# A change to a kernel

A Trainium2 kernel in Tile for eight cores. Each change is traced through the code before it is run; then its result is given, and at the end why.

## The inputs

From the reference program:

~~~python
D_MODEL = 1024
BATCH = 1
SEQ = 256
DEPTH = 1
N_HEADS = 16
HEAD_DIM = D_MODEL // N_HEADS
D_FF = ((8 * D_MODEL // 3 + 255) // 256) * 256
CONV_WIDTH = 3
N_MIXERS = 2
MOBA_BLOCK = 256
MOBA_TOPK = 3
MOBA_QCHUNK = 32
SB_QBLOCK = 128
REL_BUCKETS = 32
REL_MAX_DIST = 128
NORM_EPS = 1e-6
NEG = -1e30
kernel_name = "moba_stickbreaking_convffn_hybrid"
_drawn_inputs = setup_float32
def setup_float32(seed: int = 0) -> dict:
    key = jax.random.key(0)
    ks = jax.random.split(key, 12)
    D, F = D_MODEL, D_FF
    f32 = jnp.float32
    return {
        "x": jax.random.normal(ks[0], (BATCH, SEQ, D), f32),
        "attn_norm": 1.0 + 0.02 * jax.random.normal(ks[1], (DEPTH, D), f32),
        "w_qkv": jax.random.normal(ks[2], (DEPTH, D, 3 * D), f32) * D ** -0.5,
        "w_o": jax.random.normal(ks[3], (DEPTH, D, D), f32) * D ** -0.5,
        "rel_bias": 0.5 * jax.random.normal(ks[4], (N_HEADS, REL_BUCKETS), f32),
        "ffn_norm": 1.0 + 0.02 * jax.random.normal(ks[5], (DEPTH, D), f32),
        "w_up": jax.random.normal(ks[6], (DEPTH, D, 2 * F), f32) * D ** -0.5,
        "conv_w": jax.random.normal(ks[7], (DEPTH, CONV_WIDTH, 2 * F), f32) * CONV_WIDTH ** -0.5,
        "conv_b": 0.02 * jax.random.normal(ks[8], (DEPTH, 2 * F), f32),
        "w_down": jax.random.normal(ks[9], (DEPTH, F, D), f32) * F ** -0.5,
        "final_norm": 1.0 + 0.02 * jax.random.normal(ks[10], (D,), f32),
    }
def setup_float32(seed=0):
    import zlib
    import numpy as np
    out = dict(_drawn_inputs(seed))
    spreads = {}
    factors = {'attn_norm': 7.05, 'ffn_norm': 3.673, 'conv_b': 3.938, 'final_norm': 2.917}
    for name, (base, spread) in spreads.items():
        noise = np.random.default_rng([zlib.crc32(name.encode()), seed]).standard_normal(out[name].shape)
        drawn = base * np.exp(spread * noise) if base else spread * noise
        out[name] = __import__('jax').numpy.asarray(drawn.astype(out[name].dtype))
    for name, factor in factors.items():
        out[name] = (out[name] * factor).astype(out[name].dtype)
    return out
def setup_inputs():
    return {k: jnp.asarray(v).astype(jnp.bfloat16) for k, v in setup_float32(0).items()}
~~~

## The kernel

This version passes the check below.

~~~python
import math
import ml_dtypes
import numpy as np
import concourse.bass as bass
from concourse import mybir
BF = mybir.dt.bfloat16
F32 = mybir.dt.float32
ACT = mybir.ActivationFunctionType
ALU = mybir.AluOpType
AX = mybir.AxisListType
RG = [list(range(8))]
EPS = 1e-6
NEG = -1e30
F = 2816
FC = 352
MT = [(0, 128), (128, 128), (256, 96)]
def input_shard_spec():
    eight = ("core_a", "core_b", "hbm")
    return {
        "w_o": (None, None, eight),
        "rel_bias": (eight, None),
        "w_down": (None, eight, None),
    }
def _bucket(n):
    n = max(n, 0)
    if n < 16:
        return n
    v = 16 + int(np.float32(np.log(np.float32(n) / np.float32(16)) / np.float32(math.log(8.0))) * np.float32(16))
    return min(v, 31)
F16 = mybir.dt.float16
WOFF = 67
def _consts():
    ident = np.eye(128, dtype=np.float32)
    win = np.zeros((128, 128 + WOFF), np.float32)
    for p in range(128):
        win[p, WOFF + 4 * (p % 16)] = 1.0
    g = np.zeros((128, 128), np.float32)
    for a in range(128):
        g[a, 4 * (a // 4) : 4 * (a // 4) + 4] = 1.0
    c = np.concatenate([ident[::-1], g, win], axis=1)
    er = np.zeros((128, 15 * 128), np.float32)
    er[:, 7 * 128 : 8 * 128] = ident
    oh = np.zeros((33, 384), np.float32)
    for j in range(383):
        dist = 255 - j
        oh[_bucket(dist) if dist >= 0 else 32, j] = 1.0
    bf = ml_dtypes.bfloat16
    return ident.astype(bf), c.astype(bf), er.astype(bf), oh.astype(bf)
def kernel(tc, ins, outs):
    nc = tc.nc
    out = outs[0]
    id_np, c_np, er_np, oh_np = _consts()
    id_d = nc.inline_tensor(id_np, name="id_const")
    c_d = nc.inline_tensor(c_np, name="c_const")
    er_d = nc.inline_tensor(er_np, name="er_const")
    oh_d = nc.inline_tensor(oh_np, name="oh_const")
    scratch = nc.dram_tensor("bias_scratch", [2, 384], BF)
    ET = mybir.EngineType
    with (
        tc.sbuf_pool(name="sb", bufs=1) as sb,
        tc.psum_pool(name="ps", bufs=4) as psp,
        tc.manual_schedule(engines={ET.PE, ET.Activation, ET.SP}),
    ):
        def pr(shape, dt=F32):
            return psp.tile(shape, dt, name="bank_r", tag="r")
        def po(shape, dt=F32):
            return psp.tile(shape, dt, name="bank_o", tag="o")
        relT = sb.tile([33, 2], BF, name="relT")
        nc.vector.memset(relT[32:33, :], NEG)
        nc.scalar.dma_start(out=relT[0:32, :], in_=ins["rel_bias"].rearrange("h b -> b h"))
        xt = sb.tile([128, 2, 1024], BF, name="xt")
        xv = ins["x"][0].rearrange("(t p) d -> t p d", p=128)
        nc.sync.dma_start(out=xt[:, 0, :], in_=xv[0])
        oh = sb.tile([33, 384], BF, name="oh")
        nc.scalar.dma_start(out=oh[:], in_=oh_d[:, :])
        idt = sb.tile([128, 128], BF, name="idt")
        nc.scalar.dma_start(out=idt[:], in_=id_d[:, :])
        ident = idt[:]
        nrm = sb.tile([16, 128], BF, name="nrm")
        nc.scalar.dma_start(out=nrm[0:8, :], in_=ins["attn_norm"][0].rearrange("(k p) -> k p", p=128))
        nc.scalar.dma_start(out=nrm[8:16, :], in_=ins["ffn_norm"][0].rearrange("(k p) -> k p", p=128))
        nc.sync.dma_start(out=xt[:, 1, :], in_=xv[1])
        pid = nc.sync.partition_id()
        wq = sb.tile([128, 3, 8, 128], BF, name="wq")
        wqv = ins["w_qkv"][0].rearrange("(k p) (j n) -> p k j n", p=128, j=3)
        for j in (1, 0, 2):
            nc.sync.dma_start(out=wq[:, j], in_=wqv[:, :, j, bass.ds(pid * 128, 128)])
        cst = sb.tile([128, 256 + 128 + WOFF], BF, name="cst")
        nc.sync.dma_start(out=cst[:], in_=c_d[:, :])
        flip = cst[:, 0:128]
        gmat = cst[:, 128:256]
        win = cst[:, 256:]
        xs = sb.tile([128, 2, 128], BF, name="xs")
        nc.sync.dma_start(
            out=xs[:], in_=ins["x"][0].rearrange("(t p) d -> p t d", p=128)[:, :, bass.ds(pid * 128, 128)]
        )
        wo = sb.tile([128, 8, 128], BF, name="wo")
        nc.sync.dma_start(out=wo[:], in_=ins["w_o"][0].rearrange("(p k) n -> p k n", k=8))
        wu = sb.tile([128, 8, 2, FC], BF, name="wu")
        wuv = ins["w_up"][0].rearrange("(k p) (s f) -> p k s f", p=128, s=2)
        for kk in range(2):
            for s in range(2):
                ks = slice(4 * kk, 4 * kk + 4)
                nc.sync.dma_start(out=wu[:, ks, s, :], in_=wuv[:, ks, s, bass.ds(pid * FC, FC)])
        cw = sb.tile([8, FC], BF, name="cw")
        nc.sync.dma_start(
            out=cw[0:6, :],
            in_=ins["conv_w"][0].rearrange("j (s f) -> j s f", s=2)[:, :, bass.ds(pid * FC, FC)],
        )
        nc.sync.dma_start(
            out=cw[6:8, :], in_=ins["conv_b"][0].rearrange("(s f) -> s f", s=2)[:, bass.ds(pid * FC, FC)]
        )
        er = sb.tile([128, 1024], BF, name="er")
        nc.sync.dma_start(out=er[:], in_=er_d[:, bass.ds((7 - pid) * 128, 1024)])
        wd = sb.tile([128, 3, 1024], BF, name="wd")
        for m, (m0, ml) in enumerate(MT):
            nc.sync.dma_start(out=wd[:ml, m, :], in_=ins["w_down"][0][m0 : m0 + ml, :])
        gf = sb.tile([128, 256], BF, name="gf")
        fn = ins["final_norm"][:]
        nc.sync.dma_start(out=gf[:], in_=bass.AP(fn.tensor, 0, [[0, 32], [256, 4], [1, 256]]))
        zr = sb.tile([128, 512], BF, name="zr")
        nc.vector.memset(zr[:], 0.0)
        ones = sb.tile([128, 128], BF, name="ones")
        nc.vector.memset(ones[:], 1.0)
        def warm(n, cols=512):
            p = po([128, 512])
            for _ in range(n):
                nc.tensor.matmul(p[:, :cols], ones[:], zr[:, :cols], start=True, stop=True)
        nc.scalar.preload_act_table_set("natural_log_exp_and_others")
        onesf = sb.tile([128, 128], F32, name="onesf")
        nc.vector.memset(onesf[:], 1.0)
        epst = sb.tile([128, 1], F32, name="epst")
        nc.vector.memset(epst[:], EPS)
        vz = sb.tile([128, 2, 256], BF, name="vz")
        nc.gpsimd.memset(vz[:], 0.0)
        kz = sb.tile([128, 2, 256], F16, name="kz")
        nc.gpsimd.memset(kz[:], 0.0)
        warm(5)
        pb = pr([2, 384])
        nc.tensor.matmul(pb[:], relT[:], oh[:], start=True, stop=True)
        bv = sb.tile([2, 384], BF, name="bv")
        nc.vector.tensor_copy(bv[:], pb[:])
        nc.scalar.dma_start(out=scratch[:, :], in_=bv[:])
        band = sb.tile([128, 2, 256], BF, name="band")
        skew = bass.AP(scratch[:, :].tensor, 0, [[1, 128], [384, 2], [1, 256]])
        nc.scalar.dma_start(out=band[:], in_=skew)
        pn = pr([128, 16], BF)
        nc.tensor.transpose(pn[:], nrm[:], ident[0:16, 0:16])
        gT = sb.tile([128, 16], F32, name="gT")
        nc.vector.tensor_copy(gT[:], pn[:])
        gB = sb.tile([128, 8, 128], BF, name="gB")
        nc.gpsimd.tensor_copy(gB[:], gT[:, 0:8].unsqueeze(2).to_broadcast([128, 8, 128]))
        ssq = sb.tile([128, 2], F32, name="ssq")
        sq = sb.tile([128, 2, 1024], BF, name="sq")
        xT = sb.tile([128, 8, 256], BF, name="xT")
        for t in range(2):
            nc.scalar.activation(sq[:, t, :], xt[:, t, :], ACT.Square, accum_out=ssq[:, t : t + 1])
            px = pr([128, 8, 128], BF)
            for k in range(8):
                nc.tensor.transpose(px[:, k, :], xt[:, t, k * 128 : (k + 1) * 128], ident)
            nc.vector.tensor_copy(xT[:, 0:4, t * 128 : (t + 1) * 128], px[:, 0:4])
            nc.vector.tensor_copy(xT[:, 4:8, t * 128 : (t + 1) * 128], px[:, 4:8])
        lnm = sb.tile([128, 2], F32, name="lnm")
        rs1 = sb.tile([128, 2], F32, name="rs1")
        nc.scalar.activation(lnm[:], ssq[:], ACT.Ln, bias=epst[:], scale=1.0 / 1024)
        nc.scalar.activation(rs1[:], lnm[:], ACT.Exp, scale=-0.5)
        dgf = sb.tile([128, 2, 128], F32, name="dgf")
        for t in range(2):
            nc.vector.tensor_scalar(dgf[:, t, :], ident, rs1[:, t : t + 1], None, ALU.mult)
        wg = sb.tile([128, 3, 8, 128], F16, name="wg")
        for j in (1, 0, 2):
            nc.vector.tensor_tensor(wg[:, j], wq[:, j], gB[:], ALU.mult)
        pk = po([128, 256])
        for k in range(8):
            nc.tensor.matmul(pk[:], wg[:, 1, k], xT[:, k, :], start=k == 0, stop=k == 7)
        prb = pr([128, 256])
        for t in range(2):
            nc.tensor.matmul(prb[:, t * 128 : (t + 1) * 128], onesf[:], dgf[:, t, :], start=True, stop=True)
        rsB = sb.tile([128, 256], F32, name="rsB")
        nc.vector.tensor_copy(rsB[:], prb[:])
        for h in range(2):
            hs = slice(64 * h, 64 * h + 64)
            nc.vector.tensor_tensor(kz[hs, h, :], pk[hs, :], rsB[hs, :], ALU.mult)
        pq = po([128, 256])
        for k in range(8):
            nc.tensor.matmul(pq[:], wg[:, 0, k], xT[:, k, :], start=k == 0, stop=k == 7)
        qT = sb.tile([128, 256], F16, name="qT")
        nc.vector.scalar_tensor_tensor(qT[:], pq[:], 0.125, rsB[:], ALU.mult, ALU.mult)
        s0 = pr([128, 2, 128])
        s1 = pr([128, 2, 256])
        nc.tensor.matmul(s0[:], flip, band[:, :, 128:256], start=True, stop=False)
        nc.tensor.matmul(s1[:], flip, band[:], start=True, stop=False)
        nc.tensor.matmul(s0[:], qT[:, 0:128], kz[:, :, 0:128], start=False, stop=True)
        nc.tensor.matmul(s1[:], qT[:, 128:256], kz[:], start=False, stop=True)
        pv = po([128, 2, 128])
        for t in range(2):
            for k in range(8):
                nc.tensor.matmul(
                    pv[:, t, :], xT[:, k, t * 128 : (t + 1) * 128], wg[:, 2, k], start=k == 0, stop=k == 7
                )
        P0 = sb.tile([128, 2, 128], BF, name="P0")
        P1 = sb.tile([128, 2, 256], BF, name="P1")
        nmx = sb.tile([128, 2, 2], F32, name="nmx")
        sm = sb.tile([128, 2, 2], F32, name="sm")
        rc = sb.tile([128, 2, 2], F32, name="rc")
        sS, sP = (s0, s1), (P0, P1)
        for t in range(2):
            nc.vector.tensor_reduce(nmx[:, t, :], sS[t][:], AX.X, ALU.max, negate=True)
            for h in range(2):
                nc.scalar.activation(
                    sP[t][:, h, :], sS[t][:, h, :], ACT.Exp, bias=nmx[:, t, h : h + 1], accum_out=sm[:, t, h : h + 1]
                )
            nc.vector.reciprocal(rc[:, t, :], sm[:, t, :])
            for h in range(2):
                nc.vector.tensor_scalar(sP[t][:, h, :], sP[t][:, h, :], rc[:, t, h : h + 1], None, ALU.mult)
        for t in range(2):
            vd = vz[:, t, :]
            vdst = bass.AP(vd.tensor, vd.offset, [vd.ap[0], [192, 2], [1, 64]])
            nc.scalar.activation(vdst, pv[:, t].rearrange("p (h c) -> p h c", h=2), ACT.Copy, scale=rs1[:, t : t + 1])
        PT0 = sb.tile([128, 2, 128], BF, name="PT0")
        PT1 = sb.tile([128, 2, 2, 128], BF, name="PT1")
        oT = sb.tile([128, 256], BF, name="oT")
        p0 = pr([128, 2, 128], BF)
        for h in range(2):
            nc.tensor.transpose(p0[:, h, :], P0[:, h, :], ident)
        nc.vector.tensor_copy(PT0[:], p0[:])
        p1 = pr([128, 2, 2, 128], BF)
        for h in range(2):
            for kt in range(2):
                nc.tensor.transpose(p1[:, h, kt, :], P1[:, h, kt * 128 : (kt + 1) * 128], ident)
        o0 = po([128, 128])
        for h in range(2):
            nc.tensor.matmul(o0[:], vz[:, 0, h * 128 : h * 128 + 128], PT0[:, h, :], start=h == 0, stop=h == 1)
        nc.vector.tensor_copy(PT1[:], p1[:])
        nc.scalar.copy(oT[:, 0:128], o0[:])
        o1 = po([128, 128])
        for n, (kt, h) in enumerate([(0, 0), (0, 1), (1, 0), (1, 1)]):
            nc.tensor.matmul(o1[:], vz[:, kt, h * 128 : h * 128 + 128], PT1[:, h, kt, :], start=n == 0, stop=n == 3)
        nc.vector.tensor_copy(oT[:, 128:256], o1[:])
        og = sb.tile([128, 8, 256], BF, name="og")
        with tc.collective(replica_groups=RG, shared_outs=[og[:]], sems=1) as cc:
            inc = cc.remote_dma_broadcast_einops(
                og[:], oT[:], remote_sem=cc.sems[0], repeat="R (a k) f -> S (R a) k f", sizes={"k": 8}
            )
            cc.wait_inc(cc.sems[0], inc, acquire=[og[:]])
        cwT = sb.tile([128, 3, 8], F32, name="cwT")
        pc = pr([128, 3, 8], BF)
        for m, (m0, ml) in enumerate(MT):
            nc.tensor.transpose(pc[:ml, m, :], cw[:, m0 : m0 + ml], ident[0:8, 0:8])
        for m, (m0, ml) in enumerate(MT):
            nc.vector.tensor_copy(cwT[:ml, m, :], pc[:ml, m, :])
        for k in range(8):
            w2 = wu[:, k].rearrange("p s f -> p (s f)")
            nc.vector.tensor_scalar(w2, w2, gT[:, 8 + k : 9 + k], None, ALU.mult)
        dg = sb.tile([128, 3, 6, 128], BF, name="dg")
        for m, (m0, ml) in enumerate(MT):
            for j in range(6):
                nc.gpsimd.tensor_scalar(dg[:ml, m, j, :ml], ident[:ml, :ml], cwT[:ml, m, j : j + 1], None, ALU.mult)
        ph = pr([128, 256])
        for t in range(2):
            nc.tensor.matmul(
                ph[:, t * 128 : (t + 1) * 128], xs[:, t, :], ident, start=t == 0, stop=False, skip_group_check=True
            )
        warm(6)
        for k in range(8):
            nc.tensor.matmul(ph[:], wo[:, k, :], og[:, k, :], start=False, stop=k == 7, skip_group_check=True)
        hT = sb.tile([128, 256], BF, name="hT")
        nc.vector.tensor_copy(hT[:], ph[:])
        hg = sb.tile([128, 8, 256], BF, name="hg")
        with tc.collective(replica_groups=RG, shared_outs=[hg[:]], sems=1) as cc:
            inc = cc.remote_dma_broadcast_einops(hg[:], hT[:], remote_sem=cc.sems[0], repeat="R p f -> S p R f")
            cc.wait_inc(cc.sems[0], inc, acquire=[hg[:]])
        def perm_in(ap):
            return ap.rearrange("f (s t p) -> f t s p", s=8, t=2)
        def perm_out(ap):
            return ap.rearrange("f (t s p) -> f t s p", s=8, t=2)
        hP = sb.tile([128, 256], BF, name="hP")
        for t in range(2):
            nc.vector.tensor_copy(perm_out(hP[:])[:, t], perm_in(hT[:])[:, t])
        warm(2)
        pd = {}
        for t in range(2):
            for hf in range(2):
                p = pd[t, hf] = po([128, 512])
                nc.tensor.matmul(
                    p[:], hP[:, t * 128 : t * 128 + 128], er[:, hf * 512 : hf * 512 + 512], start=True, stop=False
                )
        hsq = sb.tile([128, 8, 256], BF, name="hsq")
        nc.vector.tensor_tensor(hsq[:, 0:4], hg[:, 0:4], hg[:, 0:4], ALU.mult)
        nc.vector.tensor_tensor(hsq[:, 4:8], hg[:, 4:8], hg[:, 4:8], ALU.mult)
        pu = {}
        def up(m, s):
            m0, ml = MT[m]
            p = pu[m, s] = pr([128, 256])
            for k in range(8):
                nc.tensor.matmul(p[:ml, :], wu[:, k, s, m0 : m0 + ml], hg[:, k, :], start=k == 0, stop=k == 7)
        uS = sb.tile([128, 6, 258], BF, name="uS")
        nc.gpsimd.memset(uS[:, :, 0:2], 0.0)
        aT = sb.tile([128, 3, 256], BF, name="aT")
        sg = sb.tile([128, 3, 256], BF, name="sg")
        rs2 = sb.tile([128, 256], F32, name="rs2")
        ln2 = sb.tile([128, 256], F32, name="ln2")
        def evac(m, s):
            m0, ml = MT[m]
            nc.vector.tensor_tensor(uS[:ml, 2 * m + s, 2:258], pu[m, s][:ml, :], rs2[:ml, :], ALU.mult)
        pcs = {}
        def conv(m, s):
            m0, ml = MT[m]
            u = uS[:ml, 2 * m + s, :]
            p = pcs[m, s] = pr([128, 256])
            for j in range(3):
                nc.tensor.matmul(p[:ml, :], dg[:ml, m, 2 * j + s, :ml], u[:, j : j + 256], start=j == 0, stop=j == 2)
        def act(m):
            m0, ml = MT[m]
            nc.scalar.activation(sg[:ml, m, :], pcs[m, 0][:ml, :], ACT.Silu, bias=cwT[:ml, m, 6:7])
            for t in range(2):
                nc.vector.scalar_tensor_tensor(
                    perm_out(aT[:ml, m, :])[:, t],
                    perm_in(pcs[m, 1][:ml, :])[:, t],
                    cwT[:ml, m, 7:8],
                    perm_in(sg[:ml, m, :])[:, t],
                    ALU.add,
                    ALU.mult,
                )
        up(0, 0)
        p2 = pr([128, 256])
        for k in range(8):
            nc.tensor.matmul(p2[:], ones[:], hsq[:, k, :], start=k == 0, stop=k == 7)
        nc.scalar.activation(ln2[:], p2[:], ACT.Ln, bias=epst[:], scale=1.0 / 1024)
        nc.scalar.activation(rs2[:], ln2[:], ACT.Exp, scale=-0.5)
        nc.scalar.preload_act_table(ACT.Silu)
        up(0, 1)
        evac(0, 0)
        evac(0, 1)
        up(1, 0)
        evac(1, 0)
        conv(0, 0)
        conv(0, 1)
        act(0)
        up(1, 1)
        evac(1, 1)
        up(2, 0)
        evac(2, 0)
        conv(1, 0)
        conv(1, 1)
        act(1)
        up(2, 1)
        evac(2, 1)
        def down(m, t, hf):
            m0, ml = MT[m]
            nc.tensor.matmul(
                pd[t, hf][:],
                aT[:ml, m, t * 128 : t * 128 + 128],
                wd[:ml, m, hf * 512 : hf * 512 + 512],
                start=False,
                stop=m == 2,
            )
        for t in range(2):
            for hf in range(2):
                down(0, t, hf)
        conv(2, 0)
        conv(2, 1)
        act(2)
        nc.scalar.preload_act_table_set("natural_log_exp_and_others")
        for t in range(2):
            for hf in range(2):
                down(1, t, hf)
        pz = pr([128, 256])
        dS = [sb.tile([128, 1024], BF, name=f"dS{t}") for t in range(2)]
        rv = [sb.tile([128, 1024], BF, name=f"rv{t}") for t in range(2)]
        for t in range(2):
            for hf in range(2):
                cs = slice(hf * 512, hf * 512 + 512)
                down(2, t, hf)
                if hf == 0:
                    nc.vector.tensor_copy(dS[t][:, cs], pd[t, hf][:])
                else:
                    nc.scalar.copy(dS[t][:, cs], pd[t, hf][:])
        with tc.collective(replica_groups=RG, shared_outs=[rv[0][:], rv[1][:]], sems=2) as cc:
            incs = [
                cc.remote_dma_broadcast_einops(
                    rv[t][:], dS[t][:], remote_sem=cc.sems[t], rearrange="R (S p) c -> S (R p) c"
                )
                for t in range(2)
            ]
            for t in range(2):
                cc.wait_inc(cc.sems[t], incs[t], acquire=[rv[t][:]])
        gmf = sb.tile([128, 128], F32, name="gmf")
        nc.gpsimd.tensor_copy(gmf[:], gmat)
        warm(5)
        for t in range(2):
            for q in range(4):
                o = WOFF - (64 * t + q)
                nc.tensor.matmul(
                    pz[:], win[:, o : o + 128], rv[t][:, q * 256 : (q + 1) * 256],
                    start=t + q == 0, stop=t + q == 4,
                )
        zs = sb.tile([128, 256], BF, name="zs")
        sz = sb.tile([128, 1], F32, name="sz")
        nc.scalar.activation(zs[:], pz[:], ACT.Square, accum_out=sz[:])
        pg = pr([128, 1])
        nc.tensor.matmul(pg[:], gmf[:], sz[:], start=True, stop=True)
        ln3 = sb.tile([128, 1], F32, name="ln3")
        rs3 = sb.tile([128, 1], F32, name="rs3")
        nc.scalar.activation(ln3[:], pg[:], ACT.Ln, bias=epst[:], scale=1.0 / 1024)
        nc.scalar.activation(rs3[:], ln3[:], ACT.Exp, scale=-0.5)
        fo = sb.tile([128, 256], BF, name="fo")
        nc.vector.scalar_tensor_tensor(fo[:], pz[:], rs3[:], gf[:], ALU.mult, ALU.mult)
        fg = sb.tile([128, 8, 256], BF, name="fg")
        with tc.collective(replica_groups=RG, shared_outs=[fg[:]], sems=1) as cc:
            inc = cc.remote_dma_broadcast_einops(fg[:], fo[:], remote_sem=cc.sems[0], repeat="R p f -> S p R f")
            cc.wait_inc(cc.sems[0], inc, acquire=[fg[:]])
        nc.sync.dma_start(out=out[0].rearrange("(r x) (q n) -> (x q) r n", r=8, q=4), in_=fg[:])
~~~

## The check

Each version is built for the chip and then run in the instruction-level simulator with its race detector on. The run must end, and the outputs must be finite and agree with the reference within bounds. A version can fail by a data race, a semaphore race, a deadlock, NaN or inf, wrong values, a read of memory that it has not written, or a refusal by the build. The simulator fills memory that was never written with NaN and refuses most reads of bytes that still belong to an earlier tile. Tile gives a tile its slot at its first write; tiles of one tag take their slots in the order in which the code first writes them, while other ready work may be reordered; a deadlock over slots is found when the kernel is built.

## Change 1, to the kernel above

~~~diff
--- before.py
+++ after.py
@@ -38,48 +38,43 @@
     for a in range(128):
         g[a, 4 * (a // 4) : 4 * (a // 4) + 4] = 1.0
     c = np.concatenate([ident[::-1], g, win], axis=1)
-    er = np.zeros((128, 15 * 128), np.float32)
-    er[:, 7 * 128 : 8 * 128] = ident
     oh = np.zeros((33, 384), np.float32)
     for j in range(383):
         dist = 255 - j
         oh[_bucket(dist) if dist >= 0 else 32, j] = 1.0
     bf = ml_dtypes.bfloat16
-    return ident.astype(bf), c.astype(bf), er.astype(bf), oh.astype(bf)
+    return ident.astype(bf), c.astype(bf), oh.astype(bf)
 def kernel(tc, ins, outs):
     nc = tc.nc
     out = outs[0]
-    id_np, c_np, er_np, oh_np = _consts()
+    id_np, c_np, oh_np = _consts()
     id_d = nc.inline_tensor(id_np, name="id_const")
     c_d = nc.inline_tensor(c_np, name="c_const")
-    er_d = nc.inline_tensor(er_np, name="er_const")
     oh_d = nc.inline_tensor(oh_np, name="oh_const")
-    scratch = nc.dram_tensor("bias_scratch", [2, 384], BF)
     ET = mybir.EngineType
     with (
         tc.sbuf_pool(name="sb", bufs=1) as sb,
         tc.psum_pool(name="ps", bufs=4) as psp,
-        tc.manual_schedule(engines={ET.PE, ET.Activation, ET.SP}),
+        tc.manual_schedule(engines={ET.PE, ET.Activation, ET.SP, ET.DVE}),
     ):
         def pr(shape, dt=F32):
             return psp.tile(shape, dt, name="bank_r", tag="r")
         def po(shape, dt=F32):
             return psp.tile(shape, dt, name="bank_o", tag="o")
-        relT = sb.tile([33, 2], BF, name="relT")
-        nc.vector.memset(relT[32:33, :], NEG)
-        nc.scalar.dma_start(out=relT[0:32, :], in_=ins["rel_bias"].rearrange("h b -> b h"))
         xt = sb.tile([128, 2, 1024], BF, name="xt")
         xv = ins["x"][0].rearrange("(t p) d -> t p d", p=128)
-        nc.sync.dma_start(out=xt[:, 0, :], in_=xv[0])
-        oh = sb.tile([33, 384], BF, name="oh")
-        nc.scalar.dma_start(out=oh[:], in_=oh_d[:, :])
+        nc.scalar.dma_start(out=xt[:, 0, :], in_=xv[0])
         idt = sb.tile([128, 128], BF, name="idt")
         nc.scalar.dma_start(out=idt[:], in_=id_d[:, :])
         ident = idt[:]
-        nrm = sb.tile([16, 128], BF, name="nrm")
-        nc.scalar.dma_start(out=nrm[0:8, :], in_=ins["attn_norm"][0].rearrange("(k p) -> k p", p=128))
-        nc.scalar.dma_start(out=nrm[8:16, :], in_=ins["ffn_norm"][0].rearrange("(k p) -> k p", p=128))
-        nc.sync.dma_start(out=xt[:, 1, :], in_=xv[1])
+        nrm = sb.tile([8, 128], BF, name="nrm")
+        nc.scalar.dma_start(out=nrm[:], in_=ins["attn_norm"][0].rearrange("(k p) -> k p", p=128))
+        nc.scalar.dma_start(out=xt[:, 1, :], in_=xv[1])
+        relT = sb.tile([33, 2], BF, name="relT")
+        nc.vector.memset(relT[32:33, :], NEG)
+        nc.gpsimd.dma_start(out=relT[0:32, :], in_=ins["rel_bias"].rearrange("h b -> b h"))
+        oh = sb.tile([33, 384], BF, name="oh")
+        nc.gpsimd.dma_start(out=oh[:], in_=oh_d[:, :])
         pid = nc.sync.partition_id()
         wq = sb.tile([128, 3, 8, 128], BF, name="wq")
         wqv = ins["w_qkv"][0].rearrange("(k p) (j n) -> p k j n", p=128, j=3)
@@ -90,18 +85,6 @@
         flip = cst[:, 0:128]
         gmat = cst[:, 128:256]
         win = cst[:, 256:]
-        xs = sb.tile([128, 2, 128], BF, name="xs")
-        nc.sync.dma_start(
-            out=xs[:], in_=ins["x"][0].rearrange("(t p) d -> p t d", p=128)[:, :, bass.ds(pid * 128, 128)]
-        )
-        wo = sb.tile([128, 8, 128], BF, name="wo")
-        nc.sync.dma_start(out=wo[:], in_=ins["w_o"][0].rearrange("(p k) n -> p k n", k=8))
-        wu = sb.tile([128, 8, 2, FC], BF, name="wu")
-        wuv = ins["w_up"][0].rearrange("(k p) (s f) -> p k s f", p=128, s=2)
-        for kk in range(2):
-            for s in range(2):
-                ks = slice(4 * kk, 4 * kk + 4)
-                nc.sync.dma_start(out=wu[:, ks, s, :], in_=wuv[:, ks, s, bass.ds(pid * FC, FC)])
         cw = sb.tile([8, FC], BF, name="cw")
         nc.sync.dma_start(
             out=cw[0:6, :],
@@ -110,14 +93,24 @@
         nc.sync.dma_start(
             out=cw[6:8, :], in_=ins["conv_b"][0].rearrange("(s f) -> s f", s=2)[:, bass.ds(pid * FC, FC)]
         )
+        xs = sb.tile([128, 2, 128], BF, name="xs")
+        nc.sync.dma_start(
+            out=xs[:], in_=ins["x"][0].rearrange("(t p) d -> p t d", p=128)[:, :, bass.ds(pid * 128, 128)]
+        )
+        g2b = sb.tile([128, 1], BF, name="g2b")
+        nc.sync.dma_start(out=g2b[:], in_=ins["ffn_norm"][0, bass.ds(pid * 128, 128)].rearrange("(p o) -> p o", o=1))
+        wo = sb.tile([128, 8, 128], BF, name="wo")
+        nc.sync.dma_start(out=wo[:], in_=ins["w_o"][0].rearrange("(p k) n -> p k n", k=8))
         er = sb.tile([128, 1024], BF, name="er")
-        nc.sync.dma_start(out=er[:], in_=er_d[:, bass.ds((7 - pid) * 128, 1024)])
-        wd = sb.tile([128, 3, 1024], BF, name="wd")
-        for m, (m0, ml) in enumerate(MT):
-            nc.sync.dma_start(out=wd[:ml, m, :], in_=ins["w_down"][0][m0 : m0 + ml, :])
-        gf = sb.tile([128, 256], BF, name="gf")
-        fn = ins["final_norm"][:]
-        nc.sync.dma_start(out=gf[:], in_=bass.AP(fn.tensor, 0, [[0, 32], [256, 4], [1, 256]]))
+        nc.gpsimd.memset(er[:], 0.0)
+        nc.sync.dma_start(out=er[:, bass.ds(pid * 128, 128)], in_=id_d[:, :])
+        wu = [sb.tile([128, 4, 2, FC], BF, name=f"wu{kk}") for kk in range(2)]
+        wuv = ins["w_up"][0].rearrange("(k p) (s f) -> p k s f", p=128, s=2)
+        def load_wu(kk, s):
+            ks = slice(4 * kk, 4 * kk + 4)
+            nc.sync.dma_start(out=wu[kk][:, :, s, :], in_=wuv[:, ks, s, bass.ds(pid * FC, FC)])
+        for s in range(2):
+            load_wu(0, s)
         zr = sb.tile([128, 512], BF, name="zr")
         nc.vector.memset(zr[:], 0.0)
         ones = sb.tile([128, 128], BF, name="ones")
@@ -135,31 +128,41 @@
         nc.gpsimd.memset(vz[:], 0.0)
         kz = sb.tile([128, 2, 256], F16, name="kz")
         nc.gpsimd.memset(kz[:], 0.0)
-        warm(5)
+        sg8 = sb.tile([128, 256], F32, name="sg8")
+        nc.gpsimd.memset(sg8[:], 0.0)
+        uS = sb.tile([128, 6, 258], BF, name="uS")
+        nc.gpsimd.memset(uS[:, :, 0:2], 0.0)
+        warm(6)
+        pn = pr([128, 8], BF)
+        nc.tensor.transpose(pn[:], nrm[:], ident[0:8, 0:8])
+        gT = sb.tile([128, 8], F32, name="gT")
+        nc.vector.tensor_copy(gT[:], pn[:])
+        ssq = sb.tile([128, 2], F32, name="ssq")
+        sq = sb.tile([128, 2, 1024], BF, name="sq")
+        xT = sb.tile([128, 8, 256], F16, name="xT")
+        def xpose(t):
+            nc.scalar.activation(sq[:, t, :], xt[:, t, :], ACT.Square, accum_out=ssq[:, t : t + 1])
+            px = pr([128, 8, 128], BF)
+            for k in range(8):
+                nc.tensor.transpose(px[:, k, :], xt[:, t, k * 128 : (k + 1) * 128], ident)
+            for k0 in (0, 4):
+                nc.vector.tensor_tensor(
+                    xT[:, k0 : k0 + 4, t * 128 : (t + 1) * 128],
+                    px[:, k0 : k0 + 4],
+                    gT[:, k0 : k0 + 4].unsqueeze(2).to_broadcast([128, 4, 128]),
+                    ALU.mult,
+                )
+        xpose(0)
         pb = pr([2, 384])
         nc.tensor.matmul(pb[:], relT[:], oh[:], start=True, stop=True)
         bv = sb.tile([2, 384], BF, name="bv")
         nc.vector.tensor_copy(bv[:], pb[:])
-        nc.scalar.dma_start(out=scratch[:, :], in_=bv[:])
         band = sb.tile([128, 2, 256], BF, name="band")
-        skew = bass.AP(scratch[:, :].tensor, 0, [[1, 128], [384, 2], [1, 256]])
-        nc.scalar.dma_start(out=band[:], in_=skew)
-        pn = pr([128, 16], BF)
-        nc.tensor.transpose(pn[:], nrm[:], ident[0:16, 0:16])
-        gT = sb.tile([128, 16], F32, name="gT")
-        nc.vector.tensor_copy(gT[:], pn[:])
-        gB = sb.tile([128, 8, 128], BF, name="gB")
-        nc.gpsimd.tensor_copy(gB[:], gT[:, 0:8].unsqueeze(2).to_broadcast([128, 8, 128]))
-        ssq = sb.tile([128, 2], F32, name="ssq")
-        sq = sb.tile([128, 2, 1024], BF, name="sq")
-        xT = sb.tile([128, 8, 256], BF, name="xT")
-        for t in range(2):
-            nc.scalar.activation(sq[:, t, :], xt[:, t, :], ACT.Square, accum_out=ssq[:, t : t + 1])
-            px = pr([128, 8, 128], BF)
-            for k in range(8):
-                nc.tensor.transpose(px[:, k, :], xt[:, t, k * 128 : (k + 1) * 128], ident)
-            nc.vector.tensor_copy(xT[:, 0:4, t * 128 : (t + 1) * 128], px[:, 0:4])
-            nc.vector.tensor_copy(xT[:, 4:8, t * 128 : (t + 1) * 128], px[:, 4:8])
+        for h in range(2):
+            row = bv[h : h + 1, :]
+            skew = bass.AP(row.tensor, row.offset, [row.ap[0], [1, 128], [1, 256]])
+            nc.gpsimd.dma_start(out=band[:, h, :], in_=skew)
+        xpose(1)
         lnm = sb.tile([128, 2], F32, name="lnm")
         rs1 = sb.tile([128, 2], F32, name="rs1")
         nc.scalar.activation(lnm[:], ssq[:], ACT.Ln, bias=epst[:], scale=1.0 / 1024)
@@ -167,12 +170,9 @@
         dgf = sb.tile([128, 2, 128], F32, name="dgf")
         for t in range(2):
             nc.vector.tensor_scalar(dgf[:, t, :], ident, rs1[:, t : t + 1], None, ALU.mult)
-        wg = sb.tile([128, 3, 8, 128], F16, name="wg")
-        for j in (1, 0, 2):
-            nc.vector.tensor_tensor(wg[:, j], wq[:, j], gB[:], ALU.mult)
         pk = po([128, 256])
         for k in range(8):
-            nc.tensor.matmul(pk[:], wg[:, 1, k], xT[:, k, :], start=k == 0, stop=k == 7)
+            nc.tensor.matmul(pk[:], wq[:, 1, k], xT[:, k, :], start=k == 0, stop=k == 7)
         prb = pr([128, 256])
         for t in range(2):
             nc.tensor.matmul(prb[:, t * 128 : (t + 1) * 128], onesf[:], dgf[:, t, :], start=True, stop=True)
@@ -183,7 +183,7 @@
             nc.vector.tensor_tensor(kz[hs, h, :], pk[hs, :], rsB[hs, :], ALU.mult)
         pq = po([128, 256])
         for k in range(8):
-            nc.tensor.matmul(pq[:], wg[:, 0, k], xT[:, k, :], start=k == 0, stop=k == 7)
+            nc.tensor.matmul(pq[:], wq[:, 0, k], xT[:, k, :], start=k == 0, stop=k == 7)
         qT = sb.tile([128, 256], F16, name="qT")
         nc.vector.scalar_tensor_tensor(qT[:], pq[:], 0.125, rsB[:], ALU.mult, ALU.mult)
         s0 = pr([128, 2, 128])
@@ -196,7 +196,7 @@
         for t in range(2):
             for k in range(8):
                 nc.tensor.matmul(
-                    pv[:, t, :], xT[:, k, t * 128 : (t + 1) * 128], wg[:, 2, k], start=k == 0, stop=k == 7
+                    pv[:, t, :], xT[:, k, t * 128 : (t + 1) * 128], wq[:, 2, k], start=k == 0, stop=k == 7
                 )
         P0 = sb.tile([128, 2, 128], BF, name="P0")
         P1 = sb.tile([128, 2, 256], BF, name="P1")
@@ -243,40 +243,65 @@
                 og[:], oT[:], remote_sem=cc.sems[0], repeat="R (a k) f -> S (R a) k f", sizes={"k": 8}
             )
             cc.wait_inc(cc.sems[0], inc, acquire=[og[:]])
+        for s in range(2):
+            nc.vector.tensor_copy(wu[1][:, 0, s, 0:1], oT[:, 255:256])
+        for s in range(2):
+            load_wu(1, s)
         cwT = sb.tile([128, 3, 8], F32, name="cwT")
         pc = pr([128, 3, 8], BF)
         for m, (m0, ml) in enumerate(MT):
             nc.tensor.transpose(pc[:ml, m, :], cw[:, m0 : m0 + ml], ident[0:8, 0:8])
-        for m, (m0, ml) in enumerate(MT):
-            nc.vector.tensor_copy(cwT[:ml, m, :], pc[:ml, m, :])
-        for k in range(8):
-            w2 = wu[:, k].rearrange("p s f -> p (s f)")
-            nc.vector.tensor_scalar(w2, w2, gT[:, 8 + k : 9 + k], None, ALU.mult)
+        nc.vector.tensor_copy(cwT[:, 0:2, :], pc[:, 0:2, :])
+        nc.vector.tensor_copy(cwT[:96, 2, :], pc[:96, 2, :])
+        g2 = sb.tile([128, 1], F32, name="g2")
+        nc.vector.tensor_copy(g2[:], g2b[:])
         dg = sb.tile([128, 3, 6, 128], BF, name="dg")
-        for m, (m0, ml) in enumerate(MT):
+        def mk_dg(m):
+            m0, ml = MT[m]
             for j in range(6):
-                nc.gpsimd.tensor_scalar(dg[:ml, m, j, :ml], ident[:ml, :ml], cwT[:ml, m, j : j + 1], None, ALU.mult)
+                nc.vector.tensor_scalar(dg[:ml, m, j, :ml], ident[:ml, :ml], cwT[:ml, m, j : j + 1], None, ALU.mult)
+        mk_dg(0)
+        mk_dg(1)
         ph = pr([128, 256])
         for t in range(2):
             nc.tensor.matmul(
                 ph[:, t * 128 : (t + 1) * 128], xs[:, t, :], ident, start=t == 0, stop=False, skip_group_check=True
             )
-        warm(6)
+        warm(9)
         for k in range(8):
             nc.tensor.matmul(ph[:], wo[:, k, :], og[:, k, :], start=False, stop=k == 7, skip_group_check=True)
         hT = sb.tile([128, 256], BF, name="hT")
-        nc.vector.tensor_copy(hT[:], ph[:])
+        nc.vector.tensor_scalar(hT[:], ph[:], g2[:], None, ALU.mult)
+        hq = sb.tile([128, 256], BF, name="hq")
+        nc.scalar.activation(hq[:], ph[:], ACT.Square)
+        pss = pr([128, 256])
+        nc.tensor.matmul(pss[:], ones[:], hq[:], start=True, stop=True)
+        srow = sb.tile([1, 256], F32, name="srow")
+        nc.vector.tensor_copy(srow[:], pss[0:1, :])
         hg = sb.tile([128, 8, 256], BF, name="hg")
-        with tc.collective(replica_groups=RG, shared_outs=[hg[:]], sems=1) as cc:
+        with tc.collective(replica_groups=RG, shared_outs=[hg[:], sg8[0:8, :]], sems=2) as cc:
             inc = cc.remote_dma_broadcast_einops(hg[:], hT[:], remote_sem=cc.sems[0], repeat="R p f -> S p R f")
+            inc2 = cc.remote_dma_broadcast_einops(
+                sg8[0:8, :], srow[:], remote_sem=cc.sems[1], repeat="R p f -> S (R p) f"
+            )
             cc.wait_inc(cc.sems[0], inc, acquire=[hg[:]])
+            cc.wait_inc(cc.sems[1], inc2, acquire=[sg8[0:8, :]])
+        wd = sb.tile([128, 3, 1024], BF, name="wd")
+        for m, (m0, ml) in enumerate(MT):
+            nc.vector.tensor_copy(wd[:ml, m, 0:1], hT[:ml, 255:256])
+        for m, (m0, ml) in enumerate(MT):
+            nc.sync.dma_start(out=wd[:ml, m, :], in_=ins["w_down"][0][m0 : m0 + ml, :])
+        gf = sb.tile([128, 256], BF, name="gf")
+        fn = ins["final_norm"][:]
+        nc.sync.dma_start(out=gf[:], in_=bass.AP(fn.tensor, 0, [[0, 32], [256, 4], [1, 256]]))
         def perm_in(ap):
             return ap.rearrange("f (s t p) -> f t s p", s=8, t=2)
         def perm_out(ap):
             return ap.rearrange("f (t s p) -> f t s p", s=8, t=2)
         hP = sb.tile([128, 256], BF, name="hP")
         for t in range(2):
-            nc.vector.tensor_copy(perm_out(hP[:])[:, t], perm_in(hT[:])[:, t])
+            nc.vector.tensor_copy(perm_out(hP[:])[:, t], perm_in(ph[:])[:, t])
+        mk_dg(2)
         warm(2)
         pd = {}
         for t in range(2):
@@ -285,17 +310,13 @@
                 nc.tensor.matmul(
                     p[:], hP[:, t * 128 : t * 128 + 128], er[:, hf * 512 : hf * 512 + 512], start=True, stop=False
                 )
-        hsq = sb.tile([128, 8, 256], BF, name="hsq")
-        nc.vector.tensor_tensor(hsq[:, 0:4], hg[:, 0:4], hg[:, 0:4], ALU.mult)
-        nc.vector.tensor_tensor(hsq[:, 4:8], hg[:, 4:8], hg[:, 4:8], ALU.mult)
+        warm(6)
         pu = {}
         def up(m, s):
             m0, ml = MT[m]
             p = pu[m, s] = pr([128, 256])
             for k in range(8):
-                nc.tensor.matmul(p[:ml, :], wu[:, k, s, m0 : m0 + ml], hg[:, k, :], start=k == 0, stop=k == 7)
-        uS = sb.tile([128, 6, 258], BF, name="uS")
-        nc.gpsimd.memset(uS[:, :, 0:2], 0.0)
+                nc.tensor.matmul(p[:ml, :], wu[k // 4][:, k % 4, s, m0 : m0 + ml], hg[:, k, :], start=k == 0, stop=k == 7)
         aT = sb.tile([128, 3, 256], BF, name="aT")
         sg = sb.tile([128, 3, 256], BF, name="sg")
         rs2 = sb.tile([128, 256], F32, name="rs2")
@@ -324,8 +345,7 @@
                 )
         up(0, 0)
         p2 = pr([128, 256])
-        for k in range(8):
-            nc.tensor.matmul(p2[:], ones[:], hsq[:, k, :], start=k == 0, stop=k == 7)
+        nc.tensor.matmul(p2[:], onesf[:], sg8[:], start=True, stop=True)
         nc.scalar.activation(ln2[:], p2[:], ACT.Ln, bias=epst[:], scale=1.0 / 1024)
         nc.scalar.activation(rs2[:], ln2[:], ACT.Exp, scale=-0.5)
         nc.scalar.preload_act_table(ACT.Silu)
~~~

### Trace

1. The diff in order:
 - `_consts`: `er` is dropped; `er_d` and the DRAM `scratch` go.
 - `manual_schedule` gains `ET.DVE`.
 - Head loads: `xt` moves to the scalar queue, `nrm` shrinks to [8,128], and `relT` and `oh` load through gpsimd.
 - sync loads: `cw`, `xs`, `g2b`, `wo`; `er` is a gpsimd memset plus an identity DMA at `pid * 128`; `wu` becomes two tiles, with `wu[1]` loaded later; `wd` and `gf` move later.
 - Early gpsimd memsets for `sg8` and `uS`; `warm(5)` becomes `warm(6)`.
 - `pn` is [128,8]; `xpose` multiplies by `gT` into an F16 `xT`; `wg` and `gB` go; `band` is read directly from `bv`.
 - After collective 1: dummy writes to `wu[1]`, then its DMAs; `mk_dg` on DVE; `g2`; `warm(9)`.
 - `hT` is scaled by `g2`; new `hq`, `pss` (tag r), `srow`; collective 2 has two sems; dummy writes to `wd`.
 - `hP` reads `ph`; `mk_dg(2)`; a new `warm(6)` after the `pd` loop (tag o).
 - `hsq` goes; `p2` is one matmul over `sg8`.

2. `er`. Before, the identity sat at column 896 of `er_d` and the window began at (7-pid)*128, so it landed at pid*128. Now the DMA writes `er[:, bass.ds(pid * 128, 128)]`: pid 0 gives 0..127, pid 3 gives 384..511, pid 7 gives 896..1023, inside 1024. The memset precedes the DMA on the same tile, so Tile orders the overlap. Same contents.

3. `band`. Old formula: scratch[h*384 + p + c]. New: `[row.ap[0], [1, 128], [1, 256]]`, from partition h of `bv`, element p+c, highest 127+255 = 382, inside 384. Could the middle dim be taken as partitions? Its step is one element inside a row, so it stays in partition h, which is what is wanted. The source repeats elements and the destination does not; the Trainium skill's DMA page lets a source repeat. The source pattern is [1,128,256] against [128,256]: the element counts agree at 32768, while acceptance of the extra unit dim is not shown by the printed lines.

4. `xT`. Before, `wg = wq * g`, with g per contraction row. Now `gT[:, k0 : k0 + 4]` multiplies chunk k of `xT`, the same contraction row d = 128k+p. `px` is the only PSUM tensor input, and `gT` is in SBUF, starting at partition 0. Matmuls pair bf16 `wq` with F16 `xT`, both 2-byte floats. `rs1` still enters through `dgf` and `vz`. Values hold.

5. Norm 2. `hT = ph * g2`, where `g2b` holds ffn_norm[pid*128+p]; the rows of `ph` on core pid are d = pid*128+p (as `xs` shows), so the gain matches, and `wu` needs no scaling. The sum of squares uses the unscaled `ph`: `hq`, then `ones` gives `pss`, whose row 0 goes to `srow`. Each core broadcasts it into `sg8[0:8]`; the other 120 rows are zeroed by the gpsimd memset. `onesf` by `sg8` adds the eight rows. `hP` now reads `ph`, keeping the residual unscaled. `ph` is read by DVE and by ScalarE: different engines on one bank, which Tile's bank tracker serialises.

6. `wu[1]`. DVE writes `wu[1][:, 0, s, 0:1]` from `oT[:, 255:256]`, then `load_wu(1, s)` overwrites every byte of that half. Does a dummy value survive? The DMA covers `[:, :, s, :]` including that column and comes later by write-after-write. The index `wu[k // 4][:, k % 4, s, ...]` gives k=0 → tile 0 row 0, k=3 → tile 0 row 3, k=7 → tile 1 row 3. The same holds for `wd`: `wd[:ml, m, 0:1]` is rewritten by its DMA, partitions 0..ml-1 only, and `down` reads only `:ml`.

7. Tag r, four slots, first writes in code order: pn, px0, pb, px1, prb, s0, s1, p0, p1, pc, ph, pss, pu(0,0), p2, pu(0,1). Could `pu(0,1)` stall on `ph`? The last readers of `ph` are the two `hP` copies, DVE instructions coded before the `up` calls, needing only `ph`. Nothing there waits on a later PE instruction. `pc` ends with the `cwT` copies, `pss` with `srow`. Tag r moves on.

8. Tag o, also four slots (`bufs=4`). `warm` takes its tile by `p = po([128, 512])`, so each call is one new o tile, first written by its first matmul. In order: warm(6), pk, pq, pv, o0, o1, warm(9), warm(2), pd(0,0), pd(0,1), pd(1,0), pd(1,1), the new warm(6), and at the end warm(5). Everything before the `pd` tiles has accessors that end before `pd` (`oT` copies for o0 and o1, `vz` copies for pv, PE itself for warm). So the four `pd` tiles can be placed, and then they occupy all four slots.

9. When are the `pd` tiles released? A release depends on all accessors of a tile. For each, `p = pd[t, hf] = po([128, 512])` is followed by the opening matmul with `stop=False`, then `down(0,...)`, `down(1,...)`, `down(2,...)`, then `nc.vector.tensor_copy(dS[t][:, cs], pd[t, hf][:])` or the `nc.scalar.copy`. All the `down` calls are coded after `up(0, 0)` through `evac(2, 1)`, hence after the new `warm(6)`.

10. Can the new `warm(6)` go ahead without a `pd` slot? It needs a fifth o tile while four are live. Can PE run `down` first? `tc.manual_schedule(engines={ET.PE, ...})` holds PE to code order, in which the warm matmuls precede every `up` and `down`. Also `down` reads `aT`, made by `act`, from `conv` and `up`, all PE work behind the warm. So warm waits for a `pd` release, the release waits for `down(2, 0, 0)`, and that stands behind warm on PE. The cycle closes on every core, independent of timing.

11. Was this present before? The earlier version had `warm(2)` ahead of the `pd` loop, and its next `warm(5)` stood after the `dS` copies, so at most four o tiles were ever live. The inserted line alone makes the fifth. Could tag r slots be borrowed? The tags have their own slots, four each, and 4 + 4 banks already use all eight banks of a partition as the Trainium skill counts them in its page on PSUM. No spare slot exists.

12. Remaining places. DVE in code order: its `hP` copies, `mk_dg(2)` and the evacuations need no PE instruction coded after them. `wd`'s dummy copies need `hT` only, and SP issues `wd` after that. Collective 2 waits `inc` on `cc.sems[0]` and `inc2` on `cc.sems[1]`, one semaphore per stream, so neither count can be met by the other. `sg8` is memset long before the broadcast; whether a remote core's write is ordered against this core's memset rests on the collective's handling of `shared_outs`, of which no line is printed.

13. Weighing. The certain fault is the slot cycle at the new `warm(6)`: five live tiles on a four-slot tag, with PE held to code order. It is met when the kernel is built. Of the doubts left above, the only one that could come earlier is a refusal of the `skew` pattern's extra unit dim, which no printed line supports. The forecast is that the build finds a deadlock over the o slots.

Verdict before the run: it deadlocks (chance of passing: 3 in 100).

### Result

The version deadlocked.

~~~text
concourse.bass_interp.DeadlockException: Deadlock detected!
Tile bank_o_396 (needed by I-397, InstMatmult from kernel.py::121) is waiting for a slot of tag 'o' of pool 'ps' (bufs=4); all of that tag's slots are held by bank_o_388, bank_o_390, bank_o_392, bank_o_394.
If the tiles on a line above must be live at the same time, raise bufs= for their tag or give some of them another tag.
Core 0, ins I-398, InstMatmult from kernel.py::121 deadlocked waiting for instruction I-397, InstMatmult from kernel.py::121 to start in instruction I-398
Core 0, ins I-399, InstMatmult from kernel.py::121 deadlocked waiting for instruction I-398, InstMatmult from kernel.py::121 to start in instruction I-399
Core 0, ins I-408, InstMatmult from kernel.py::319 deadlocked waiting for instruction I-402, InstMatmult from kernel.py::121 to start in instruction I-408
Core 0, ins I-409, InstMatmult from kernel.py::319 deadlocked waiting for instruction I-408, InstMatmult from kernel.py::319 to start in instruction I-409
Core 0, ins I-410, InstMatmult from kernel.py::319 deadlocked waiting for instruction I-409, InstMatmult from kernel.py::319 to start in instruction I-410
Core 0, ins I-412, InstMatmult from kernel.py::319 deadlocked waiting for instruction I-411, InstMatmult from kernels/tile_own_b
~~~

## Trying a fix

Steps 8 to 11 found it: bank_o_396, first written by I-397, is the new warm(6) tile; bank_o_388, bank_o_390, bank_o_392 and bank_o_394 are the four pd tiles. The message, cut at its end, confirms this. The six matmuls must precede pd, joining warm(2).

~~~diff
--- before.py
+++ after.py
@@ -303,5 +303,5 @@
             nc.vector.tensor_copy(perm_out(hP[:])[:, t], perm_in(ph[:])[:, t])
         mk_dg(2)
-        warm(2)
+        warm(8)
         pd = {}
         for t in range(2):
@@ -311,5 +311,4 @@
                     p[:], hP[:, t * 128 : t * 128 + 128], er[:, hf * 512 : hf * 512 + 512], start=True, stop=False
                 )
-        warm(6)
         pu = {}
         def up(m, s):
~~~

The eight matmuls share one o tile that only PE touches, so it is free again before the four pd tiles need their slots, and the next o tile is the last warm(5), after the dS copies. Tag r is unchanged and never needs a fifth live tile, also with DVE in code order. The remaining risk is what the deadlock hid: the skewed read of bv, the zeroing of sg8 against remote writes, or the values. Chance of passing: 85 in 100.

The patched version passed the check.

The run confirms that the build finds slots for every tile and that the outputs agree; the patched version was not run on a chip. The patch removes the fault itself: no new o tile is first written between the `pd` openings and the `dS` copies. All six added matmuls stay, but they give up their place between the `pd` openings and `up(0, 0)`. "must precede pd" is too strong. The message also offers another tag: by the code, a warm tile taken with tag r could stay in its place, since `ph` and `pss` are released without any later PE instruction. The message's other offer, more `bufs=`, does not fit here while tag r keeps its four slots, because the two tags with four slots each already fill the eight banks.

## Why change 1 failed

A tile's slot comes back only after its last accessor, so when every slot of a tag is held, the first write of a new tile must not stand, on an engine in code order, ahead of work that each of the releases needs. That work is an accessor itself or something that an accessor waits for. In this kernel the rule applies through `bufs=4` together with `manual_schedule`.

On a chip. The build stops while the instructions are being ordered, so no program exists and nothing reaches a chip.

The trace in hindsight. The forecast was right, by the right cause. Steps 8 to 10 decided it: four `pd` tiles, a fifth o tile, PE in code order.

Step 11's account of `warm(2)` and `warm(5)` holds when recounted against the code, as do the four slots, 382 and 32768. Its "No spare slot exists" holds for a fifth tile of tag o, but not for a warm tile that is given tag r.

The failing run settles the slot count of tag 'o'. The patched version's pass settles step 3's doubt whether the `skew` pattern is accepted, and shows that the race detector finds nothing against the `sg8` memset and the remote writes; step 12 had left that to `shared_outs`, whose workings are not printed. Step 13 placed the stop at the build, as it came.

To carry over. When a call that takes a pool tile is inserted between the first write and the last use of other tiles on the same tag, count the live tiles against `bufs`. If the tag is full, check whether at least one release can come without work that stands behind the new instruction on an engine held to code order, counting also what the last user waits for.
